# A change to a kernel

A Trainium2 kernel in raw Bass. Each change is traced through the code before it is run; then its result is given, and at the end why.

## The inputs

From the reference program:

~~~python
D_MODEL = 1024
BATCH = 1
SEQ = 1024
DEPTH = 2
N_HEADS = 8
HEAD_DIM = 64
ATT_WIDTH = N_HEADS * HEAD_DIM
POOL_GROUPS = 4
POOL_WIDTH = D_MODEL - ATT_WIDTH
POOL_GROUP_DIM = POOL_WIDTH // POOL_GROUPS
POOL_WINDOWS = (2, 4, 8, 16)
MIX_WIDTH = ATT_WIDTH + POOL_WIDTH
IN_WIDTH = 3 * ATT_WIDTH + POOL_WIDTH
DILATED_BRANCHES = ((128, 1), (512, 4), (2048, 16))
ROT_DIM = HEAD_DIM // 4
ROPE_THETA = 500000.0
N_EXPERT_GROUPS = 4
EXPERTS_PER_GROUP = 4
N_EXPERTS = N_EXPERT_GROUPS * EXPERTS_PER_GROUP
TOP_K_IN_GROUP = 2
D_EXPERT = D_MODEL // 4
RMS_EPS = 1e-6
NEG_INF = -1e30
kernel_name = "hybrid_dilated_attn_pool_hiermoe"
_drawn_inputs = setup_inputs
def setup_inputs(seed: int = 0) -> dict:
    key = jax.random.key(seed)
    ks = jax.random.split(key, 16)
    f32 = jnp.float32
    nrm = lambda k, shape: jax.random.normal(k, shape, dtype=f32)
    return {
        "x": nrm(ks[0], (BATCH, SEQ, D_MODEL)),
        "norm1_gain": 1.0 + 0.02 * nrm(ks[1], (DEPTH, D_MODEL)),
        "w_in": nrm(ks[2], (DEPTH, D_MODEL, IN_WIDTH)) * D_MODEL ** -0.5,
        "q_norm_gain": 1.0 + 0.02 * nrm(ks[3], (DEPTH, HEAD_DIM)),
        "k_norm_gain": 1.0 + 0.02 * nrm(ks[4], (DEPTH, HEAD_DIM)),
        "w_pool": nrm(ks[5], (DEPTH, POOL_GROUPS, POOL_GROUP_DIM, POOL_GROUP_DIM)) * POOL_GROUP_DIM ** -0.5,
        "pool_scale": 1.0 + 0.02 * nrm(ks[6], (DEPTH, POOL_WIDTH)),
        "w_out": nrm(ks[7], (DEPTH, MIX_WIDTH, D_MODEL)) * MIX_WIDTH ** -0.5,
        "norm2_gain": 1.0 + 0.02 * nrm(ks[8], (DEPTH, D_MODEL)),
        "w_group": nrm(ks[9], (DEPTH, D_MODEL, N_EXPERT_GROUPS)) * D_MODEL ** -0.5,
        "b_group": 0.01 * nrm(ks[10], (DEPTH, N_EXPERT_GROUPS)),
        "w_router": nrm(ks[11], (DEPTH, D_MODEL, N_EXPERTS)) * D_MODEL ** -0.5,
        "b_router": 0.01 * nrm(ks[12], (DEPTH, N_EXPERTS)),
        "w_gate": nrm(ks[13], (DEPTH, N_EXPERTS, D_MODEL, D_EXPERT)) * D_MODEL ** -0.5,
        "w_up": nrm(ks[14], (DEPTH, N_EXPERTS, D_MODEL, D_EXPERT)) * D_MODEL ** -0.5,
        "w_down": nrm(ks[15], (DEPTH, N_EXPERTS, D_EXPERT, D_MODEL)) * D_EXPERT ** -0.5,
    }
def setup_inputs(seed=0):
    import zlib
    import numpy as np
    out = dict(_drawn_inputs(seed))
    spreads = {}
    factors = {'q_norm_gain': 6.743, 'k_norm_gain': 8.0, 'b_group': 2.873, 'b_router': 4.261}
    for name, (base, spread) in spreads.items():
        noise = np.random.default_rng([zlib.crc32(name.encode()), seed]).standard_normal(out[name].shape)
        drawn = base * np.exp(spread * noise) if base else spread * noise
        out[name] = __import__('jax').numpy.asarray(drawn.astype(out[name].dtype))
    for name, factor in factors.items():
        out[name] = (out[name] * factor).astype(out[name].dtype)
    return out
~~~

## The kernel

This version passes the check below. Parts that the changes do not touch are left out, as marked.

~~~python
import math
from contextlib import ExitStack
import numpy as np
import concourse.bass as bass
from concourse import mybir
P = 128
DEPTH, SEQ, D = 2, 1024, 1024
HEADS, HD = 8, 64
ATT = HEADS * HD
NG, GD = 4, 128
POOL_WINDOWS = (2, 4, 8, 16)
BRANCHES = ((128, 1), (512, 4), (2048, 16))
ROT, THETA = HD // 4, 500000.0
EG, EPG = 4, 4
NE, FE = EG * EPG, 256
EPS = 1e-6
NEG = -1e30
T = SEQ // P
K = D // P
PAIRS = HEADS // 2
BLOCKS = (2 * SEQ - NE) // P + NE
# ... lines 22 to 34 left out
G1, G2, PSC = 0, K, 2 * K
ROWS_A = HEADS * T
GQK = 2 * K + NG
BIAS_R = GQK + 2 * HD
NPAR = BIAS_R + NR
RING = 3
SLOTS = 4
# ... lines 42 to 59 left out
    for at, table in zip((C_COS, C_SIN), both):
# ... lines 61 to 70 left out
def trunk(nc, x, norm1_gain, w_in, q_norm_gain, k_norm_gain, w_pool, pool_scale, w_out,
# ... lines 72 to 75 left out
    ds = bass.ds
    ctx = ExitStack()
    with ctx:
        def sb(name, shape, dt=f32):
            return ctx.enter_context(nc.sbuf_tensor(name, shape, dt))
        def sem(name):
# ... lines 82 to 87 stand in the diff
        AT_U = AT_V + T * ATT
        AT_K = AT_U + NG * (PAD + SEQ)
        AT_Q = AT_K + 4 * SEQ
        big_start = -(-nc.sbuf_base // 32) * 32
        big = sb("big", [P, AT_Q + 4 * SEQ])
        def part(name, at, size):
            return nc.alloc_sbuf_tensor_at(name, [P, size], f32r, offset=big_start + 4 * at)[:, :]
        W = big[:, 0:AT_V].rearrange("p (c k n) -> p c k n", c=4, k=K)
        v_r = big[:, AT_V:AT_U]
        uT = big[:, AT_U:AT_K].rearrange("p (g s) -> p g s", g=NG)
        kT_r = big[:, AT_K:AT_Q]
        qT_r = big[:, AT_Q:AT_Q + 4 * SEQ]
        arena_start = -(-nc.sbuf_base // 32) * 32
        AT_A = (arena_start - big_start) // 4
        A = sb("arena", [P, 8192])
# ... lines 103 to 105 left out
        par = sb("par", [P, NPAR])
# ... lines 107 to 111 left out
        block_e = sb("block_e", [P, 32], i32)
        start_i = sb("start_i", [P, NE + 1], i32)
        ps = ctx.enter_context(nc.psum_tensor("ps", [P, 8, 512], f32))
        qT = qT_r[:, :].rearrange("p (a s) -> p a s", a=PAIRS)
        kT = kT_r[:, :].rearrange("p (a s) -> p a s", a=PAIRS)
        attT, poolT = qT, kT
        v = v_r[:, :].rearrange("p (t c) -> p t c", t=T)
        u_flat = big[:, AT_U:AT_U + K * 512]
        gate_bits = A[:, 7680:7680 + 6 * T].bitcast(i32).rearrange("p (k c) -> p k c", k=3)
# ... lines 121 to 127 stand in the diff
        HALF_IN = K * 512 // 2
        w_o = [W[:, h, :, :] for h in range(2)]
        w_o_lo = [part(f"w_o_lo{h}", h * K * 512, K * 512) for h in range(2)]
        w_o_hi = [part(f"w_o_hi{h}", (2 + h) * K * 512, K * 512) for h in range(2)]
        cat_hi = [part(f"cat_hi{i}", AT_V + i * D, D).rearrange("p (k n) -> p k n", n=P) for i in range(2)]
        cat_lo = [part(f"cat_lo{i}", AT_V + (2 + i) * D, D).rearrange("p (k n) -> p k n", n=P) for i in range(2)]
        par_rows = kT_r[0:DEPTH * GQK, 0:P]
        AT_E, E_GU, E_ALL = AT_V // 2, K * 2 * FE, K * 2 * FE + 2 * D
# ... lines 136 to 140 left out
        def ring(at, size, n=2, inner=None):
# ... lines 142 to 155 left out
        att = kT_r.rearrange("p (a t c) -> p a t c", a=PAIRS, c=P)
        prT = ring(3072, SEQ, inner=P)
        pr = ring(5120, SEQ) + [A[:, 2048:3072]]
        xs2 = ring(2048, D)
        h2T = ring(4096, D, inner=P)
        in_row = A[:, 4096:5120].bitcast(f16).rearrange("p (c r) -> p c r", r=P)
        in_block = A[:, 5120:5376].bitcast(f16).rearrange("p (c b) -> p c b", b=32)
# ... lines 163 to 170 stand in the diff
        low = cst[:, C_LOW:C_LOW + P]
        ones = cst[:, C_ONE:C_ONE + P]
# ... lines 173 to 180 left out
        win_split = sem("win_split")
# ... lines 182 to 212 left out
        op_done = sem("op_done")
        x_upd = sem("x_upd")
        sd2 = sem("sd2")
        xs2_ready = sem("xs2_ready")
        xt2_done = sem("xt2_done")
        h2T_ready = sem("h2T_ready")
        rt_done = sem("rt_done")
        logits = sem("logits")
        ge_ready = sem("ge_ready")
        ge_exp = sem("ge_exp")
        dm_ready = sem("dm_ready")
        dm_exp = sem("dm_exp")
        onehots = sem("onehots")
        ranks = sem("ranks")
        located = sem("located")
        listed = sem("listed")
        rows_known = sem("rows_known")
        routed = sem("routed")
        gate_parts = sem("gate_parts")
        gates_listed = sem("gates_listed")
        y_whole = sem("y_whole")
        x_whole = sem("x_whole")
# ... lines 235 to 240 stand in the diff
        a_t_done = sem("a_t_done")
        aT_ready = sem("aT_ready")
        dn_done = sem("dn_done")
        y0_ready = sem("y0_ready")
        y1_ready = sem("y1_ready")
        rows_t = sem("rows_t")
        rows_in = sem("rows_in")
        s_passed = sem("s_passed")
        def upto(l, per_layer, n):
            return l * per_layer + n + BIAS
# ... lines 251 to 257 left out
        s_wout = [sem(f"s_wout{c}") for c in range(2)]
        s_wpool = sem("s_wpool")
        s_tok = [sem(f"s_tok{i}") for i in range(2)]
# ... lines 261 to 266 stand in the diff
        USES = [(BLOCKS + RING - 1 - i) // RING for i in range(RING)]
        class Chain:
            def __init__(self, eng, s):
                self.eng, self.s, self.n = eng, s, 0
            def link(self, ins):
                ins.then_inc(self.s, 1)
# ... lines 273 to 300 left out
        def first(t):
            return isinstance(t, int) and t == 0
        def last(t, n):
            return isinstance(t, int) and t == n - 1
        def spread(ap, n):
            return ap.unsqueeze(2).to_broadcast([ap.shape[0], ap.shape[1], n])
        places, at = {}, 6656
# ... lines 308 to 315 left out
        at = 0
# ... lines 317 to 322 left out
        def R(name, inner=None):
# ... lines 324 to 327 left out
        def _(sp):
            sp.sem_inc(w_loaded, BIAS)
            sp.dma_start(xr[:, 0, :], x[0, 0:P, :]).then_inc(s_x[0], 16)
# ... lines 331 to 334 left out
            def load_in(l, i, c):
                win = w_in[ds(l, 1), :, :].rearrange("a (k p) n -> p (a k) n", p=P)
                for g in range(2):
                    k = slice(g * K // 2, (g + 1) * K // 2)
                    sp.dma_start(raw_in[i][:, k, :], win[:, k, c * 512:(c + 1) * 512]).then_inc(s_win[i][g], 16)
            load_in(0, 1, 2)
            sp.dma_start(cst[:, C_ID + P:C_ALL], consts[:, C_ID + P:C_ALL]).then_inc(s_cst, 16)
            for l in range(DEPTH):
                for src, at, n in ((q_norm_gain, GQK, HD), (k_norm_gain, GQK + HD, HD), (b_group, BIAS_R, EG),
                                   (b_router, BIAS_R + EG, NE)):
                    sp.dma_start(par_all[:, l, at:at + n], src[l, :].partition_broadcast(P)).then_inc(s_par, 16)
            sp.wait_ge(s_ms, 2)
            with sp.Fori(0, DEPTH) as l:
                wout = w_out[ds(l, 1), :, :].rearrange("a (k p) n -> p (a k) n", p=P)
# ... lines 349 to 354 stand in the diff
                    .then_inc(s_wpool, 16)
                with sp.If(l > 0):
                    sp.wait_ge(x_whole, upto(l, 1, 0))
                    sp.sem_inc(s_passed, 1)
                    for t in range(2):
                        sp.dma_start(xr[:, t, :], out[t * P:(t + 1) * P, :]).then_inc(s_again[t], 16)
# ... lines 361 to 363 left out
                    for i in range(RING):
                        sp.wait_ge(s_xg[i], l * (16 * USES[i]))
                        sp.sem_inc(s_passed, 1)
                    sp.wait_ge(s_add, upto_added(l, 0))
                    sp.sem_inc(s_passed, 1)
                    for t in range(2, T):
                        sp.dma_start(xr[:, t, :], out[t * P:(t + 1) * P, :]).then_inc(s_again[t], 16)
                    for t in range(2, T):
                        sp.wait_ge(s_again[t], l * 16)
                        sp.sem_inc(x_ready, 1)
# ... lines 374 to 379 stand in the diff
                    sp.dma_start(w_o[h], wout[:, :, h * 512:(h + 1) * 512]).then_inc(s_wout[h], 16)
                def load_expert(e, slot):
                    at = e + l * NE
                    for w, c in ((w_gate, 0), (w_up, FE)):
                        sp.dma_start(w_gu[slot][:, :, c:c + FE],
                                     w.rearrange("l e (k p) f -> p (l e) k f", p=P)[:, ds(at, 1), :, :]
                                     .rearrange("p a k f -> p (a k) f")).then_inc(s_w[slot], 16)
                    sp.dma_start(w_dn[slot],
                                 w_down.rearrange("l e (k p) f -> p (l e) k f", p=P)[:, ds(at, 1), :, :]
                                 .rearrange("p a k f -> p (a k) f")).then_inc(s_w[slot], 16)
                def report(slot, use):
# ... lines 391 to 402 stand in the diff
                report(0, 0)
                sp.wait_ge(routed, upto(l, 1, 1))
                sp.sem_inc(s_passed, 1)
                with sp.Fori(1, NE // SLOTS) as g:
                    for i in range(SLOTS):
                        e, slot = g * SLOTS + i, (i + 2) % SLOTS
                        ended = sp.value_load(start_i[0:1, ds(e - SLOTS + 1, 1)], min_val=0, max_val=BLOCKS)
                        sp.wait_ge(dn_done, upto(l, BLOCKS, ended))
# ... lines 411 to 416 stand in the diff
            nc.gpsimd.memset(st[:, 159:160], EPS).then_inc(s_ms, 1)
            nc.gpsimd.memset(start_i[:, :], BLOCKS).then_inc(s_ms, 1)
# ... lines 419 to 424 left out
            pool.dma_start(xr[:, 1, :], x[0, P:2 * P, :]).then_inc(s_x[1], 16)
            pool.wait_ge(s_win[1][1], 16)
            for t in range(2, T):
                pool.dma_start(xr[:, t, :], x[0, t * P:(t + 1) * P, :]).then_inc(s_x[t], 16)
# ... lines 429 to 438 left out
            with pool.Fori(0, DEPTH) as l:
# ... lines 440 to 448 left out
                def pool_group(g):
# ... lines 450 to 463 left out
                    ins = nc.gpsimd.tensor_tensor(out=u[:, PAD:], in0=src[:, PAD:], in1=u[:, PAD:],
# ... lines 465 to 487 left out
                def load_rows(j, slot, m):
                    if not first(j):
                        pool.wait_ge(xtm_done, upto(l, BLOCKS, j - RING + 1))
                        pool.wait_ge(s_xg[slot], l * (16 * USES[slot]) + 16 * m)
                        pool.sem_inc(s_passed, 1)
# ... lines 493 to 495 left out
                def add_rows(j):
                    pool.wait_ge(y_whole, upto(l, BLOCKS, j + 1))
                    pool.sem_inc(s_passed, 1)
                    pool.indirect_dma_start(
                        out=out, out_offset=bass.IndirectOffsetOnAxis(ap=row_dst[:, j:j + 1], axis=0),
                        in_=y[j % RING], in_offset=None, compute_op=ALU.add).then_inc(s_add, 16)
                pool.wait_ge(s_base, (l + 1) * (16 * T))
                pool.sem_inc(s_passed, 1)
                for j in range(BLOCKS):
                    load_rows(j, j % RING, j // RING)
# ... lines 506 to 509 left out
            pool.wait_ge(s_add, upto_added(DEPTH, 0))
        @block.scalar
# ... lines 512 to 518 stand in the diff
            for g in range(2):
                k = slice(g * K // 2, (g + 1) * K // 2)
                a_.dma_start(raw_in[0][:, k, :], w_in[0, :, 0:512].rearrange("(k p) n -> p k n", p=P)[:, k, :])\
# ... lines 522 to 524 left out
            def square_x(l, t, par_):
# ... lines 526 to 530 left out
                sc.activation(st[:, 2 + par_:3 + par_], st[:, par_:par_ + 1], ACT.Sqrt,
                              bias=eps, scale=1.0 / D).then_inc(sd1, 1)
            def in_high(l, i):
                raw = raw_in[i].rearrange("p k n -> p (k n)")
                for g in range(2):
                    c = slice(g * HALF_IN, (g + 1) * HALF_IN)
                    a_.wait_ge(s_win[i][g], l * 16 + 16)
                    sc.activation(w_in_hi[i % 2][:, c], raw[:, c], ACT.Copy).then_inc(win_top, 1)
            def first_gain(l):
                sc.activation(par[:, G1:G1 + K], par_flat[:, ds(l * NPAR + G1, K)], ACT.Copy).then_inc(gain_in, 1)
# ... lines 541 to 550 left out
            with a_.Fori(0, DEPTH) as l:
# ... lines 552 to 641 left out
                def store_tokens(t, par_):
                    a_.wait_ge(xs2_ready, upto(l, T, t + 1))
                    a_.dma_start(token_rows[ds(t * P, P), :], xs2[par_]).then_inc(s_tok[par_], 16)
                    a_.dma_start(out[ds(t * P, P), :], xr[:, t, :]).then_inc(s_base, 16)
                def cat_high(t, par_):
                    if not first(t):
                        a_.wait_ge(op_done, upto(l, T, t - 1))
                    sc.activation(cat_hi[par_][:, 0:4, :], attT[:, :, ds(t * P, P)], ACT.Copy)
                    sc.activation(cat_hi[par_][:, 4:8, :], poolT[:, :, ds(t * P, P)], ACT.Copy).then_inc(cat_top, 1)
# ... lines 651 to 654 left out
                def out_act(t, par_, m):
# ... lines 656 to 660 left out
                    ch.link(sc.activation(junk2, xr[:, t, :], ACT.Square, accum_out=st[:, par_:par_ + 1]))
                    sc.activation(st[:, 2 + par_:3 + par_], st[:, par_:par_ + 1], ACT.Sqrt,
                                      bias=eps, scale=1.0 / D).then_inc(sd2, 1)
                steps(a_, T, out_act, ch)
                store_tokens(T - 1, (T - 1) % 2)
                a_.wait_ge(ge_ready, upto(l, 1, 1))
# ... lines 667 to 673 stand in the diff
                    sc.activation(y[slot][:, 512:1024], ps[:, 5, :], ACT.Copy).then_inc(y1_ready, 1)
                    a_.wait_ge(y0_ready, upto(l, BLOCKS, t + 1))
                    a_.wait_ge(y1_ready, upto(l, BLOCKS, t + 1))
                    if not first(t):
# ... lines 678 to 685 stand in the diff
                    sc.activation(aT, ps[:, 3, 0:FE].rearrange("p (k c) -> p k c", c=P), ACT.Copy).then_inc(aT_ready, 1)
                def maybe_down(t, slot, m):
# ... lines 688 to 693 stand in the diff
                    with a_.Else():
                        a_.sem_inc(y1_ready, 1)
                        a_.sem_inc(y_whole, 1)
                def maybe_act(t, slot, m):
                    with a_.If(used > t):
                        moe_act(t, slot, m)
                    with a_.Else():
# ... lines 701 to 713 stand in the diff
                    in_high(l + 1, 1)
        @block.vector
        def _(dve):
            ve = nc.vector
# ... lines 718 to 724 stand in the diff
                ch.link(ve.tensor_scalar(tmp, ss, scale, EPS, ALU.mult, ALU.add))
                ch.link(ve.reciprocal(r, sd))
                ch.link(ve.tensor_tensor(out=tmp, in0=tmp, in1=r, op=ALU.mult))
                ch.link(ve.tensor_tensor(out=tmp, in0=tmp, in1=r, op=ALU.mult))
                ch.link(ve.tensor_scalar(tmp, tmp, -0.5, 1.5, ALU.mult, ALU.add))
                ch.link(ve.tensor_tensor(out=r, in0=tmp, in1=r, op=ALU.mult))
            def times_gain(dst, gain, banks, waited):
                for h in range(2):
                    ins = ve.tensor_tensor(out=dst[:, 4 * h:4 * h + 4, :],
                                           in0=ps[:, banks + h, :].rearrange("p (a c) -> p a c", c=P),
                                           in1=spread(gain[:, 4 * h:4 * h + 4], P), op=ALU.mult)
                ins.then_inc(waited, 1)
            def norm_x(l, t, par_):
# ... lines 738 to 741 left out
                ve.tensor_scalar(xs, xr[:, t, :], r, None, ALU.mult).then_inc(xs_ready, 1)
            def norm_x_again(l, t):
                dve.wait_ge(xt_done, upto(l, 2 * T, T + t))
                dve.sem_inc(s_passed, 1)
                ch.link(ve.tensor_copy(st[:, 7:8], st[:, ds(128 + t, 1)]))
                ve.tensor_scalar(xs, xr[:, t, :], st[:, 7:8], None, ALU.mult).then_inc(xs_ready, 1)
            def gain1(l, n, par_):
                dve.wait_ge(xt_done, upto(l, 2 * T, n + 1))
                hi, lo = hT_hi[par_], hT_lo[par_]
                for h in range(2):
                    ins = ve.tensor_tensor(out=hi[:, 4 * h:4 * h + 4, :],
# ... lines 753 to 755 left out
                for k in range(K):
                    ins = ve.scalar_tensor_tensor(out=lo[:, k, :], in0=ps[:, k // 4, (k % 4) * P:(k % 4 + 1) * P],
# ... lines 758 to 760 left out
            def in_low(l, i, halves=range(2)):
                raw = raw_in[i].rearrange("p k n -> p (k n)")
                for g in halves:
                    c = slice(g * HALF_IN, (g + 1) * HALF_IN)
                    dve.wait_ge(win_top, upto(l, 8, 2 * i + g + 1))
                    ve.tensor_tensor(out=w_in_lo[i % 2][:, c], in0=raw[:, c],
                                     in1=w_in_hi[i % 2][:, c].bitcast(f32), op=ALU.subtract).then_inc(win_split, 1)
# ... lines 768 to 827 left out
            with dve.Fori(0, DEPTH) as l:
# ... lines 829 to 845 left out
                def mask(m):
                    n, i, b = m % 16, m % T, m % 2
                    nk = (i + 1) * P
                    if m >= 3:
                        j = m - 3
                        if j % T >= 4:
                            dve.wait_ge(pt1_done, upto(l, 8 * PAIRS, 4 * (j // T) + j % T - 3))
                        else:
                            dve.wait_ge(pt0_done, upto(l, ROWS_A, j + 1))
                    dve.wait_ge(s_done, upto(l, ROWS_A, m + 1))
                    dve.sem_inc(s_passed, 1)
                    ve.tensor_tensor_reduce(
                        out=pr[m % 3][:, 0:nk], in0=ps[:, 2 * b:2 * b + 2, :].rearrange("p a c -> p (a c)")[:, 0:nk],
                        in1=cst[:, C_MASK + SEQ - nk:C_MASK + SEQ], scale=-1.0, scalar=3.0e38, op0=ALU.add,
                        op1=ALU.min, accum_out=st[:, 64 + n:65 + n]).then_inc(sm_ready, 1)
                def half_evac(m):
                    i, b = m % T, m % 2
                    dve.wait_ge(pt1_done, upto(l, 8 * PAIRS, 4 * (m // T) + i - 3))
                    if m >= 2:
                        dve.wait_ge(pv_done, upto(l, ROWS_A, m - 1))
                    ve.tensor_copy(prT[b][:, 4:i + 1, :], ps[:, 5, 0:(i - 3) * P]
                                   .rearrange("p (a c) -> p a c", c=P)).then_inc(pt1_ev, 1)
                def over_sum(hd):
                    p, a = hd // 2, hd % 2
                    den, r = st[:, 80 + T * a:80 + T * (a + 1)], st[:, 112 + T * a:112 + T * (a + 1)]
                    dve.wait_ge(p_ready, upto(l, ROWS_A, T * hd + T))
                    ch.link(ve.reciprocal(r, den))
                    dve.wait_ge(pv_done, upto(l, ROWS_A, T * hd + T))
                    ve.tensor_tensor(out=att[:, p, :, HD * a:HD * (a + 1)],
                                     in0=ps[:, 6 + a, :].rearrange("p (t c) -> p t c", c=HD),
                                     in1=spread(r, HD), op=ALU.mult).then_inc(o_ev, 1)
                ch.restart()
                mask(0)
# ... lines 879 to 888 stand in the diff
                        q_and_k_low(p, 1, 2 * p + 1)
                    if n == 11 and p < PAIRS - 1:
                        q_and_k_low(p + 1, 0, 2 * p + 2)
                over_sum(HEADS - 1)
                for n in range(2 * NG):
                    g, h = n // 2, n % 2
                    dve.wait_ge(pm_done, upto(l, 2 * NG, n + 1))
                    ve.tensor_scalar(poolT[:, g, 512 * h:512 * h + 512], ps[:, n % 4, :],
                                         par[:, PSC + g:PSC + g + 1], None, ALU.mult).then_inc(poolT_ready, 1)
                ch.restart()
                def add_bias(t, par_):
                    dve.wait_ge(rt_done, upto(l, T, t + 1))
                    ve.tensor_tensor(out=R("lg", NR)[:, ds(t, 1), :],
                                         in0=ps[:, 6 + par_, 0:NR].unsqueeze(1),
# ... lines 903 to 909 stand in the diff
                        ins = ve.tensor_tensor(out=cat_lo[par_][:, c:c + 4, :], in0=src[:, :, ds(t * P, P)],
# ... lines 911 to 916 stand in the diff
                    if not first(t):
                        gain2(t - 1, 1 - par_)
                    dve.wait_ge(op_done, upto(l, T, t + 1))
                    ve.tensor_tensor(out=xr[:, t, :], in0=ps[:, 2 * par_:2 * par_ + 2, :].rearrange("p a c -> p (a c)"),
                                         in1=xr[:, t, :], op=ALU.add).then_inc(x_upd, 1)
                    dve.wait_ge(sd2, upto(l, T, t + 1))
# ... lines 923 to 929 stand in the diff
                gain2(T - 1, (T - 1) % 2)
                add_bias(T - 1, (T - 1) % 2)
# ... lines 932 to 934 left out
                dsc = desc.unsqueeze(1).to_broadcast([P, T, 4])
# ... lines 936 to 978 left out
                big = R("tmp")[:, 0:NE * T].rearrange("p (e t) -> p e t", t=T)
                tt(big, spread(R("cnt"), T), cst[:, C_THR:C_THR + T].unsqueeze(1).to_broadcast([P, NE, T]), ALU.is_gt)
                ch.link(ve.tensor_reduce(R("te"), big, AX.X, ALU.add))
                big = R("tmp")[:, 0:NE * NE].rearrange("p (e f) -> p e f", f=NE)
# ... lines 983 to 1006 left out
                dve.wait_ge(listed, upto(l, 1, 1))
                ve.tensor_scalar(row_tok[:, :], ps[:, 2, 0:32], -1.0, 0.0, ALU.add, ALU.max).then_inc(rows_known, 1)
                ch.link(ve.tensor_copy(start_i[:, 0:NE], R("start")))
                ch.link(ve.tensor_tensor(out=start_i[:, NE:NE + 1], in0=R("start")[:, NE - 1:NE],
                                         in1=R("te")[:, NE - 1:NE], op=ALU.add))
                big = R("tmp3").rearrange("p (j e) -> p j e", e=NE)
                tt(big, cst[:, C_JJ:C_JJ + 32].unsqueeze(2).to_broadcast([P, 32, NE]),
                   R("start").unsqueeze(1).to_broadcast([P, 32, NE]), ALU.is_ge)
                ch.link(ve.tensor_reduce(R("bef"), big, AX.X, ALU.add))
# ... lines 1016 to 1021 stand in the diff
                ve.tensor_scalar(gate_bits[:, 0, :], bits, 0x7FF, None, ALU.bitwise_and)
                ve.tensor_scalar(gate_bits[:, 1, :], bits, 11, 0x7FF, ALU.logical_shift_right, ALU.bitwise_and)
# ... lines 1024 to 1027 left out
                for k in range(3):
                    ins = ve.tensor_tensor(out=in_gate[:, :, k, :], in0=R("tmp3", 32), in1=spread(parts[:, k, :], 32),
                                           op=ALU.mult)
                ins.then_inc(gate_parts, 1)
                ch.link(ve.tensor_scalar(R("spare"), ps[:, 2, 0:32], 0.0, None, ALU.is_equal))
                tt(R("spare"), R("spare"), cst[:, C_SPARE:C_SPARE + 32], ALU.mult)
                ch.link(ve.scalar_tensor_tensor(out=row_dst[:, :], in0=ps[:, 2, 0:32], scalar=-1.0, in1=R("spare"),
# ... lines 1035 to 1042 stand in the diff
                    ve.tensor_copy(y[slot][:, 0:512], ps[:, 4, :]).then_inc(y0_ready, 1)
                rows_evac(0)
                dve.wait_ge(gates_listed, upto(l, 1, 1))
                ch.link(ve.tensor_copy(list_bits[:, :, :].rearrange("p k b -> p (k b)"), ps[:, 7, 0:96]))
                ch.link(ve.scalar_tensor_tensor(out=list_bits[:, 1, :], in0=list_bits[:, 2, :], scalar=11,
# ... lines 1048 to 1060 stand in the diff
                    with dve.If(used > t):
                        y_evac(t, slot, m)
                        dve.wait_ge(a_ready, upto(l, BLOCKS, t + 1))
                        if not last(t, BLOCKS):
                            dve.wait_ge(xgT_ready, upto(l, BLOCKS, t + 2))
                        dve.wait_ge(y0_ready, upto(l, BLOCKS, t + 1))
                        dve.sem_inc(s_passed, 1)
                    with dve.Else():
                        dve.sem_inc(y0_ready, 1)
                def maybe_dve(t, slot, m):
                    with dve.If(used > t):
                        moe_dve(t, slot, m)
                    with dve.Else():
# ... lines 1074 to 1084 stand in the diff
                    in_low(l + 1, 1)
                    norm_x(l + 1, 1, 1)
                    gain1(l + 1, 1, 1)
                    dve.wait_ge(params, upto(l + 1, 1, 1))
                    norm_qk(l + 1, 0, 0, 0)
                ch.restart()
        @block.tensor
# ... lines 1092 to 1098 stand in the diff
            te.transpose(ps[:, 7, 0:DEPTH * GQK], par_rows, ident[0:DEPTH * GQK, 0:DEPTH * GQK]).then_inc(rows_t, 1)
            def transposes(bank, srcs):
                for i, src in enumerate(srcs):
                    ins = te.transpose(ps[:, bank + i // 4, (i % 4) * P:(i % 4 + 1) * P], src, ident)
                return ins
            def cols(ap, n):
                return [ap[:, i * P:(i + 1) * P] for i in range(n)]
            with pe.Fori(0, DEPTH) as l:
# ... lines 1107 to 1109 left out
                def z(par_, i, split):
                    hi = w_in_hi[i].rearrange("p (k n) -> p k n", k=K)
                    lo = w_in_lo[i].rearrange("p (k n) -> p k n", k=K)
                    for k in range(K):
                        if split is not None and k % (K // 2) == 0:
                            pe.wait_ge(win_split, upto(l, 8, 2 * split + k // (K // 2) + 1))
                        for n, (a, b) in enumerate(((hT_hi, hi), (hT_hi, lo), (hT_lo, hi))):
                            ins = te.matmul(ps[:, 2 + 2 * par_ + i, :], a[par_][:, k, :], b[:, k, :],
                                            start=k == 0 and n == 0, stop=k == K - 1 and n == 2)
                    ins.then_inc(z_done, 1)
# ... lines 1120 to 1157 left out
                def scores(m):
# ... lines 1159 to 1164 left out
                    for c in range(0, nk, 512):
# ... lines 1166 to 1168 left out
                        ins = te.matmul(ps[:, 2 * b + c // 512, 0:w], q_parts[a][:, i * P:(i + 1) * P],
# ... lines 1170 to 1180 left out
                def probs_v(m):
# ... lines 1182 to 1187 left out
                    for j in range(i + 1):
                        ins = te.matmul(ps[:, 6 + hd % 2, i * HD:(i + 1) * HD], prT[b][:, j, :],
# ... lines 1190 to 1221 left out
                def project(par_, h):
                    hi = w_o_hi[h].rearrange("p (k n) -> p k n", k=K)
                    lo = w_o_lo[h].rearrange("p (k n) -> p k n", k=K)
                    for k in range(K):
                        for n, (a, b) in enumerate(((cat_hi, hi), (cat_hi, lo), (cat_lo, hi))):
                            ins = te.matmul(ps[:, 2 * par_ + h, :], a[par_][:, k, :], b[:, k, :],
# ... lines 1228 to 1234 left out
                def router(t, par_):
                    pe.wait_ge(h2T_ready, upto(l, T, t + 1))
                    for k in range(K):
                        ins = te.matmul(ps[:, 6 + par_, 0:P], h2T[par_][:, k, :],
# ... lines 1239 to 1263 left out
                te.matmul(ps[:, 1, 0:T * NE], ones, R("M"), start=True, stop=True).then_inc(ranks, 1)
                for k in range(2):
                    pe.wait_ge(located, upto(l, 2, k + 1))
                    for c in range(k * T, (k + 1) * T):
                        ins = te.matmul(ps[:, 2, 0:32], in_row[:, c, :], in_block[:, c, :],
                                        start=c == 0, stop=c == 2 * T - 1)
                ins.then_inc(listed, 1)
                def xtm(t, slot, m):
                    pe.wait_ge(s_xg[slot], l * (16 * USES[slot]) + 16 * (m + 1))
                    if first(t):
                        pe.wait_ge(routed, upto(l, 1, 1))
                    else:
                        pe.wait_ge(xgT_ready, upto(l, BLOCKS, t))
                    transposes(0, cols(xg[slot], K)).then_inc(xtm_done, 1)
                def weights(t):
# ... lines 1279 to 1289 stand in the diff
                    if not first(t):
                        pe.wait_ge(y0_ready, upto(l, BLOCKS, t))
                        pe.wait_ge(y1_ready, upto(l, BLOCKS, t))
                    pe.sem_inc(s_passed, 1)
                    at = weights(t)
                    for h in range(2):
                        for k in range(2):
                            ins = te.matmul(ps[:, 4 + h, :], aT[:, k, :], big[:, ds(at + (E_GU + k * D + 512 * h), 512)],
# ... lines 1298 to 1315 stand in the diff
                        down(t - 1)
                    pe.wait_ge(a_ready, upto(l, BLOCKS, t + 1))
                    transposes(3, cols(act, 2)).then_inc(a_t_done, 1)
                def maybe_down(t):
                    with pe.If(used > t):
                        down(t)
                        if not last(t, BLOCKS):
                            pe.wait_ge(xtm_done, upto(l, BLOCKS, t + 2))
                        pe.wait_ge(dn_done, upto(l, BLOCKS, t + 1))
                        pe.sem_inc(s_passed, 1)
                    with pe.Else():
                        pe.sem_inc(dn_done, 1)
                def maybe_pe(t, slot, m):
                    with pe.If(used > t):
# ... lines 1330 to 1335 stand in the diff
                        pe.sem_inc(a_t_done, 1)
                steps(pe, BLOCKS, moe_pe, ring=RING, sure=SURE, maybe=maybe_pe)
                maybe_down(BLOCKS - 1)
_INS = ["x", "norm1_gain", "w_in", "q_norm_gain", "k_norm_gain", "w_pool", "pool_scale", "w_out", "norm2_gain",
# ... lines 1340 to 1352 left out
~~~

## The check

Each version is built for the chip and then run in the instruction-level simulator with its race detector on. The run must end, and the outputs must be finite and agree with the reference within bounds. A version can fail by a data race, a semaphore race, a deadlock, NaN or inf, wrong values, a read of memory that it has not written, or a refusal by the build. The simulator fills memory that was never written with NaN and refuses most reads of bytes that still belong to an earlier tile.

## Change 1, to the kernel above

~~~diff
--- before.py
+++ after.py
@@ -82,6 +82,7 @@
             return ctx.enter_context(nc.semaphore(name))
         ctx.enter_context(nc.allow_non_contiguous_dma(reason="small parameters, once"))
         token_rows = nc.dram_tensor("token_rows", (SEQ, D), f32, kind="Internal").ap()
+        xr_start = -(-nc.sbuf_base // 32) * 32
         xr = sb("x_res", [P, T, D])
         PAD = 16
         AT_V = 4 * K * 512
@@ -121,7 +122,7 @@
         list_bits = A[:, 7744:7840].bitcast(i32).rearrange("p (k b) -> p k b", k=3)
         list_gate = A[:, 7840:7872]
         row_dst = A[:, 7872:7904].bitcast(i32)
-        raw_in = [W[:, 1, :, :], W[:, 3, :, :], kT_r.rearrange("p (k n) -> p k n", k=K),
+        raw_in = [u_flat.rearrange("p (k n) -> p k n", k=K), W[:, 3, :, :], kT_r.rearrange("p (k n) -> p k n", k=K),
                   u_flat.rearrange("p (k n) -> p k n", k=K)]
         w_in_hi = [part(f"w_in_hi{i}", 2 * i * K * 512, K * 512) for i in range(2)]
         w_in_lo = [part(f"w_in_lo{i}", (2 * i + 1) * K * 512, K * 512) for i in range(2)]
@@ -163,8 +164,14 @@
         in_gate = A[:, 5376:6144].bitcast(f16).rearrange("p (c k b) -> p c k b", k=3, b=32)
         junk2 = A[:, 6144:6656].bitcast(bf16)
         xg = [xr[:, 2 + i, :] for i in range(RING)]
-        xgT = A[:, 3072:4096].rearrange("p (k n) -> p k n", n=P)
-        sg, act = A[:, 4096:4352], A[:, 4352:4608]
+        xgT_hi = nc.alloc_sbuf_tensor_at("xgT_hi", [P, D], f32r, offset=xr_start)[:, :].rearrange("p (k n) -> p k n", n=P)
+        xgT_lo = nc.alloc_sbuf_tensor_at("xgT_lo", [P, D], f32r, offset=xr_start + 4 * D)[:, :].rearrange("p (k n) -> p k n", n=P)
+        HALF_GU = K * 2 * FE // 2
+        gu_hi = [part(f"gu_hi{i}", at, HALF_GU) for i, at in enumerate((0, 2 * HALF_GU, AT_A))]
+        gu_lo = [part(f"gu_lo{i}", at + HALF_GU, HALF_GU) for i, at in enumerate((0, 2 * HALF_GU, AT_A))]
+        gain2_row = A[:, 0:D]
+        experts = big[:, :]
+        sg, act = A[:, 7904:8160], A[:, 4352:4608]
         aT = A[:, 4608:4864].rearrange("p (k n) -> p k n", n=P)
         y = [xr[:, 2 + RING + i, :] for i in range(RING)]
         ident = cst[:, C_ID:C_ID + P]
@@ -235,6 +242,10 @@
         w_loaded = sem("w_loaded")
         xtm_done = sem("xtm_done")
         xgT_ready = sem("xgT_ready")
+        xg_top = sem("xg_top")
+        gu_top = sem("gu_top")
+        gu_split = sem("gu_split")
+        gu_half = sem("gu_half")
         gu_done = sem("gu_done")
         silu_done = sem("silu_done")
         a_ready = sem("a_ready")
@@ -261,6 +272,7 @@
         s_w = [sem(f"s_w{i}") for i in range(SLOTS)]
         s_xg = [sem(f"s_xg{i}") for i in range(RING)]
         s_base, s_add = sem("s_base"), sem("s_add")
+        s_gain2 = sem("s_gain2")
         s_again = [sem(f"s_again{t}") for t in range(T)]
         s_ms = sem("s_ms")
         s_dve, s_act, s_pool = sem("s_dve"), sem("s_act"), sem("s_pool")
@@ -349,6 +361,7 @@
                 with sp.If(l > 0):
                     used = sp.value_load(start_i[0:1, NE:NE + 1], min_val=2 * SEQ // P, max_val=BLOCKS)
                     sp.wait_ge(dn_done, upto(l, BLOCKS, used - BLOCKS))
+                    sp.wait_ge(gu_split, upto(l, 2 * BLOCKS, 0))
                     load_in(l, 1, 2)
                 sp.wait_ge(pm_done, upto(l, 2 * NG, 0))
                 sp.dma_start(wpool[:, :, :], w_pool[ds(l, 1), :, :, :].rearrange("a g c e -> c (a g) e"))\
@@ -374,6 +387,7 @@
                 sp.wait_ge(rows_t, 1)
                 sp.wait_ge(x_ready, upto(l, T, T))
                 load_in(l, 2, 1)
+                sp.wait_ge(win_split, upto(l, 8, 2))
                 load_in(l, 3, 3)
                 sp.wait_ge(z_done, upto(l, 4 * T, 4 * T - 1))
                 for h in range(2):
@@ -391,12 +405,12 @@
                     sp.wait_ge(s_w[slot], l * (48 * (NE // SLOTS)) + 48 * (use + 1))
                     sp.sem_inc(w_loaded, 1)
                 sp.wait_ge(pm_done, upto(l, 2 * NG, 2 * NG))
+                sp.dma_start(gain2_row, norm2_gain[ds(l, 1), :].to_broadcast([P, D])).then_inc(s_gain2, 16)
                 sp.wait_ge(cat_ready, upto(l, T, T))
                 load_expert(0, 2)
                 load_expert(1, 3)
                 report(2, 0)
                 sp.wait_ge(op_done, upto(l, T, T))
-                load_in((l + 1) % DEPTH, 0, 0)
                 load_expert(2, 0)
                 report(3, 0)
                 load_expert(3, 1)
@@ -411,6 +425,10 @@
                         load_expert(e, slot)
                         report((slot - 1) % SLOTS, g if i else g - 1)
                 report(1, NE // SLOTS - 1)
+                with sp.If(l < DEPTH - 1):
+                    ended = sp.value_load(start_i[0:1, NE - 3:NE - 2], min_val=0, max_val=BLOCKS)
+                    sp.wait_ge(dn_done, upto(l, BLOCKS, ended))
+                    load_in((l + 1) % DEPTH, 0, 0)
         @block.gpsimd
         def _(pool):
             ch = Chain(pool, s_pool)
@@ -512,7 +530,7 @@
         def _(a_):
             sc = nc.scalar
             for s in (params, q_high_in, k_high_in, win_top, gain_in, sd1, sqz_done, sdz, cat_top, v_copied, u_copied, t_evac, p_ready, pt0_ev, at_ev, sd2,
-                      ge_exp, dm_exp, silu_done, aT_ready, y1_ready, y_whole, x_whole):
+                      ge_exp, dm_exp, silu_done, aT_ready, y1_ready, y_whole, x_whole, xg_top, gu_top):
                 a_.sem_inc(s, BIAS)
             for s in s_tok:
                 a_.sem_inc(s, 1)
@@ -667,7 +685,17 @@
                 sc.activation(R("ee"), R("ge"), ACT.Exp).then_inc(ge_exp, 1)
                 a_.wait_ge(dm_ready, upto(l, 1, 1))
                 sc.activation(R("e2"), R("dm"), ACT.Exp).then_inc(dm_exp, 1)
-                in_high(l + 1, 0)
+                def gu_high(t, slot, h):
+                    e = a_.value_load(block_e[0:1, ds(t, 1)], min_val=0, max_val=NE - 1)
+                    a_.wait_ge(w_loaded, upto(l, NE, e + 1))
+                    a_.sem_inc(s_passed, 1)
+                    at = ((e + 2) % SLOTS) * E_ALL + AT_E
+                    sc.activation(gu_hi[(2 * slot + h) % 3], experts[:, ds(at + h * HALF_GU, HALF_GU)],
+                                  ACT.Copy).then_inc(gu_top, 1)
+                def rows_high(t):
+                    a_.wait_ge(xtm_done, upto(l, BLOCKS, t + 1))
+                    sc.activation(xgT_hi, ps[:, 0:2, :].rearrange("p a (k n) -> p (a k) n", n=P), ACT.Copy)\
+                        .then_inc(xg_top, 1)
                 def moe_down(t, slot, m):
                     a_.wait_ge(dn_done, upto(l, BLOCKS, t + 1))
                     a_.wait_ge(y_whole, upto(l, BLOCKS, t + 2 - RING))
@@ -678,8 +706,16 @@
                         a_.wait_ge(s_add, upto_added(l, t))
                     a_.sem_inc(y_whole, 1)
                 def moe_act(t, slot, m):
+                    if not last(t, BLOCKS):
+                        gu_high(t + 1, (slot + 1) % RING, 0)
+                        a_.wait_ge(gu_half, upto(l, BLOCKS, t + 1))
+                        a_.sem_inc(s_passed, 1)
+                        gu_high(t + 1, (slot + 1) % RING, 1)
                     a_.wait_ge(gu_done, upto(l, BLOCKS, t + 1))
                     sc.activation(sg, ps[:, 2, 0:FE], ACT.Silu).then_inc(silu_done, 1)
+                    if not last(t, BLOCKS):
+                        a_.wait_ge(xgT_ready, upto(l, BLOCKS, t + 1))
+                        rows_high(t + 1)
                     if not first(t):
                         moe_down(t - 1, *before(slot, m))
                     a_.wait_ge(a_t_done, upto(l, BLOCKS, t + 1))
@@ -688,6 +724,9 @@
                     with a_.If(used > t):
                         a_.wait_ge(silu_done, upto(l, BLOCKS, t + 1))
                         a_.wait_ge(aT_ready, upto(l, BLOCKS, t + 1))
+                        if not last(t, BLOCKS):
+                            a_.wait_ge(gu_split, upto(l, 2 * BLOCKS, 2 * t + 4))
+                            a_.wait_ge(xg_top, upto(l, BLOCKS, t + 2))
                         moe_down(t, slot, m)
                         a_.wait_ge(s_add, upto_added(l, t + 1))
                         a_.sem_inc(x_whole, 1)
@@ -701,13 +740,25 @@
                         maybe_down(t - 1, *before(slot, m))
                         a_.sem_inc(silu_done, 1)
                         a_.sem_inc(aT_ready, 1)
+                        if not last(t, BLOCKS):
+                            a_.sem_inc(gu_top, 2)
+                            a_.sem_inc(xg_top, 1)
                 a_.wait_ge(routed, upto(l, 1, 1))
                 a_.sem_inc(s_passed, 1)
                 used = a_.value_load(start_i[0:1, NE:NE + 1], min_val=2 * SEQ // P, max_val=BLOCKS)
+                for h in range(2):
+                    gu_high(0, 0, h)
+                for i in range(2):
+                    a_.wait_ge(s_tok[i], (l + 1) * (16 * (T // 2)) + 1)
+                    a_.sem_inc(s_passed, 1)
+                a_.wait_ge(s_base, (l + 1) * (16 * T))
+                a_.sem_inc(s_passed, 1)
+                rows_high(0)
                 steps(a_, BLOCKS, moe_act, ring=RING, sure=SURE, maybe=maybe_act)
                 maybe_down(BLOCKS - 1, (BLOCKS - 1) % RING, (BLOCKS - 1) // RING)
                 with a_.If(l < DEPTH - 1):
                     ch.restart()
+                    in_high(l + 1, 0)
                     sc.activation(st[:, 158:159], eps, ACT.Sqrt)
                     square_x(l + 1, 0, 0)
                     first_gain(l + 1)
@@ -718,7 +769,7 @@
             ch = Chain(dve, s_dve)
             for s in (staged, win_split, xs_ready, hT_ready, var_ready, zqk_free, qk_ready, sm_ready, pt1_ev, o_ev,
                       poolT_ready, cat_ready, x_upd, xs2_ready, h2T_ready, logits, ge_ready, dm_ready, onehots, located, rows_known, routed,
-                      xgT_ready, a_ready, y0_ready, gate_parts):
+                      xgT_ready, a_ready, y0_ready, gate_parts, gu_split):
                 dve.sem_inc(s, BIAS)
             ch.link(ve.memset(wr_all[:, DEPTH * K * NR:], 0.0))
             def rsqrt(ss, sd, r, tmp, scale):
@@ -879,10 +930,10 @@
                 mask(1)
                 for m in range(ROWS_A):
                     p, n = m // 16, m % 16
+                    if m + 2 < ROWS_A:
+                        mask(m + 2)
                     if m % T >= 4:
                         half_evac(m)
-                    if m + 2 < ROWS_A:
-                        mask(m + 2)
                     if m >= T and m % T == 1:
                         over_sum(m // T - 1)
                     if n == 3:
@@ -903,7 +954,7 @@
                                          in1=par[:, BIAS_R:BIAS_R + NR].unsqueeze(1), op=ALU.add).then_inc(logits, 1)
                 def gain2(t, par_):
                     dve.wait_ge(xt2_done, upto(l, T, t + 1))
-                    times_gain(h2T[par_], par[:, G2:G2 + K], 4, h2T_ready)
+                    ve.tensor_copy(h2T[par_], ps[:, 4:6, :].rearrange("p a (k n) -> p (a k) n", n=P)).then_inc(h2T_ready, 1)
                 def cat_low(t, par_):
                     dve.wait_ge(cat_top, upto(l, T, t + 1))
                     for c, src in ((0, attT), (4, poolT)):
@@ -911,6 +962,7 @@
                                                in1=cat_hi[par_][:, c:c + 4, :].bitcast(f32), op=ALU.subtract)
                     ins.then_inc(cat_ready, 1)
                 cat_low(0, 0)
+                dve.wait_ge(s_gain2, l * 16 + 16)
                 def out_dve(t, par_, m):
                     if not last(t, T):
                         cat_low(t + 1, 1 - par_)
@@ -923,7 +975,8 @@
                     r = st[:, 8 + par_:9 + par_]
                     rsqrt(st[:, par_:par_ + 1], st[:, 2 + par_:3 + par_], r, st[:, 6:7], 1.0 / D)
                     dve.wait_ge(s_tok[par_], l * (16 * (T // 2)) + 16 * m + 1)
-                    ve.tensor_scalar(xs2[par_], xr[:, t, :], r, None, ALU.mult).then_inc(xs2_ready, 1)
+                    ve.scalar_tensor_tensor(out=xs2[par_], in0=xr[:, t, :], scalar=r, in1=gain2_row,
+                                            op0=ALU.mult, op1=ALU.mult).then_inc(xs2_ready, 1)
                     if not first(t):
                         add_bias(t - 1, 1 - par_)
                 steps(dve, T, out_dve, ch)
@@ -1016,6 +1069,16 @@
                 ve.tensor_scalar(block_e[:, :], R("bef"), -1.0, None, ALU.add).then_inc(routed, 1)
                 dve.wait_ge(routed, upto(l, 1, 1))
                 dve.sem_inc(s_passed, 1)
+                def gu_low(t, slot, h):
+                    dve.wait_ge(gu_top, upto(l, 2 * BLOCKS, 2 * t + h + 1))
+                    dve.sem_inc(s_passed, 1)
+                    e = dve.value_load(block_e[0:1, ds(t, 1)], min_val=0, max_val=NE - 1)
+                    at = ((e + 2) % SLOTS) * E_ALL + AT_E
+                    i = (2 * slot + h) % 3
+                    ve.tensor_tensor(out=gu_lo[i], in0=experts[:, ds(at + h * HALF_GU, HALF_GU)],
+                                     in1=gu_hi[i].bitcast(f32), op=ALU.subtract).then_inc(gu_split, 1)
+                for h in range(2):
+                    gu_low(0, 0, h)
                 dve.wait_ge(s_base, (l + 1) * (16 * T))
                 dve.sem_inc(s_passed, 1)
                 bits = gate_w[:, :, :].rearrange("p k t -> p (k t)").bitcast(i32)
@@ -1035,8 +1098,9 @@
                                                 op0=ALU.add, op1=ALU.add))
                 used = dve.value_load(start_i[0:1, NE:NE + 1], min_val=2 * SEQ // P, max_val=BLOCKS)
                 def rows_evac(t):
-                    dve.wait_ge(xtm_done, upto(l, BLOCKS, t + 1))
-                    times_gain(xgT, par[:, G2:G2 + K], 0, xgT_ready)
+                    dve.wait_ge(xg_top, upto(l, BLOCKS, t + 1))
+                    ve.tensor_tensor(out=xgT_lo, in0=ps[:, 0:2, :].rearrange("p a (k n) -> p (a k) n", n=P),
+                                     in1=xgT_hi.bitcast(f32), op=ALU.subtract).then_inc(xgT_ready, 1)
                 def y_evac(t, slot, m):
                     dve.wait_ge(dn_done, upto(l, BLOCKS, t + 1))
                     dve.wait_ge(y_whole, upto(l, BLOCKS, t + 2 - RING))
@@ -1048,13 +1112,15 @@
                                                 in1=list_bits[:, 1, :], op0=ALU.logical_shift_left, op1=ALU.bitwise_or))
                 ch.link(ve.scalar_tensor_tensor(out=list_gate[:, :].bitcast(i32), in0=list_bits[:, 1, :], scalar=11,
                                                 in1=list_bits[:, 0, :], op0=ALU.logical_shift_left, op1=ALU.bitwise_or))
-                in_low(l + 1, 0)
                 def moe_dve(t, slot, m):
                     if not last(t, BLOCKS):
-                        rows_evac(t + 1)
+                        for h in range(2):
+                            gu_low(t + 1, (slot + 1) % RING, h)
                     dve.wait_ge(silu_done, upto(l, BLOCKS, t + 1))
                     ve.scalar_tensor_tensor(out=act, in0=ps[:, 2, FE:2 * FE], scalar=list_gate[:, ds(t, 1)], in1=sg,
                                             op0=ALU.mult, op1=ALU.mult).then_inc(a_ready, 1)
+                    if not last(t, BLOCKS):
+                        rows_evac(t + 1)
                     if not first(t):
                         y_evac(t - 1, *before(slot, m))
                 def maybe_evac(t, slot, m):
@@ -1074,11 +1140,13 @@
                         maybe_evac(t - 1, *before(slot, m))
                         if not last(t, BLOCKS):
                             dve.sem_inc(xgT_ready, 1)
+                            dve.sem_inc(gu_split, 2)
                         dve.sem_inc(a_ready, 1)
                 steps(dve, BLOCKS, moe_dve, ring=RING, sure=SURE, maybe=maybe_dve)
                 maybe_evac(BLOCKS - 1, (BLOCKS - 1) % RING, (BLOCKS - 1) // RING)
                 ch.restart()
                 with dve.If(l < DEPTH - 1):
+                    in_low(l + 1, 0)
                     norm_x(l + 1, 0, 0)
                     dve.wait_ge(gain_in, upto(l + 1, 1, 1))
                     gain1(l + 1, 0, 0)
@@ -1092,7 +1160,7 @@
         def _(pe):
             te = nc.tensor
             for s in (xt_done, z_done, tqk_done, s_done, pt0_done, pt1_done, pv_done, at_done, pm_done,
-                      op_done, xt2_done, rt_done, ranks, listed, gates_listed, xtm_done, gu_done, a_t_done, dn_done):
+                      op_done, xt2_done, rt_done, ranks, listed, gates_listed, xtm_done, gu_done, gu_half, a_t_done, dn_done):
                 pe.sem_inc(s, BIAS)
             pe.wait_ge(s_id, 16)
             pe.wait_ge(s_rows, 3 * 16)
@@ -1279,11 +1347,18 @@
                     e = pe.value_load(block_e[0:1, ds(t, 1)], min_val=0, max_val=NE - 1)
                     pe.wait_ge(w_loaded, upto(l, NE, e + 1))
                     return ((e + 2) % SLOTS) * E_ALL + AT_E
-                def gate_up(t):
-                    at = weights(t)
+                def gate_up(t, slot):
                     for k in range(K):
-                        ins = te.matmul(ps[:, 2, :], xgT[:, k, :], big[:, ds(at + k * 2 * FE, 2 * FE)],
-                                        start=k == 0, stop=k == K - 1)
+                        h = k // (K // 2)
+                        if k % (K // 2) == 0:
+                            pe.wait_ge(gu_split, upto(l, 2 * BLOCKS, 2 * t + h + 1))
+                        c = slice(k % (K // 2) * 2 * FE, (k % (K // 2) + 1) * 2 * FE)
+                        hi, lo = gu_hi[(2 * slot + h) % 3][:, c], gu_lo[(2 * slot + h) % 3][:, c]
+                        for n, (a, b) in enumerate(((xgT_hi, hi), (xgT_hi, lo), (xgT_lo, hi))):
+                            ins = te.matmul(ps[:, 2, :], a[:, k, :], b, start=k == 0 and n == 0,
+                                            stop=k == K - 1 and n == 2)
+                        if k == K // 2 - 1:
+                            ins.then_inc(gu_half, 1)
                     ins.then_inc(gu_done, 1)
                 def down(t):
                     pe.wait_ge(aT_ready, upto(l, BLOCKS, t + 1))
@@ -1298,18 +1373,22 @@
                                             start=k == 0, stop=k == 1)
                     ins.then_inc(dn_done, 1)
                 xtm(0, 0, 0)
-                pe.wait_ge(gate_parts, upto(l, 1, 1))
-                for c in range(2 * T):
-                    ins = te.matmul(ps[:, 7, 0:96], in_row[:, c, :], in_gate[:, c, :, :].rearrange("p k b -> p (k b)"),
-                                    start=c == 0, stop=c == 2 * T - 1)
-                ins.then_inc(gates_listed, 1)
                 used = pe.value_load(start_i[0:1, NE:NE + 1], min_val=2 * SEQ // P, max_val=BLOCKS)
+                def list_gates():
+                    pe.wait_ge(gate_parts, upto(l, 1, 1))
+                    for c in range(2 * T):
+                        ins = te.matmul(ps[:, 7, 0:96], in_row[:, c, :],
+                                        in_gate[:, c, :, :].rearrange("p k b -> p (k b)"),
+                                        start=c == 0, stop=c == 2 * T - 1)
+                    ins.then_inc(gates_listed, 1)
                 def moe_pe(t, slot, m):
                     pe.wait_ge(xgT_ready, upto(l, BLOCKS, t + 1))
                     if not first(t):
                         pe.wait_ge(a_ready, upto(l, BLOCKS, t))
                     pe.sem_inc(s_passed, 1)
-                    gate_up(t)
+                    gate_up(t, slot)
+                    if first(t):
+                        list_gates()
                     if not last(t, BLOCKS):
                         xtm(t + 1, *after(slot, m))
                     if not first(t):
@@ -1330,6 +1409,7 @@
                         moe_pe(t, slot, m)
                     with pe.Else():
                         maybe_down(t - 1)
+                        pe.sem_inc(gu_half, 1)
                         pe.sem_inc(gu_done, 1)
                         if not last(t, BLOCKS):
                             pe.sem_inc(xtm_done, 1)
~~~

### Trace

1. Hunks in order.
- `xr_start` is the byte base of `x_res`.
- `raw_in[0]` moves from W[:,1] (big 4096:8192) to `u_flat` (20480:24576).
- `xgT_hi`/`xgT_lo` alias xr rows 0 and 1. `gu_hi`/`gu_lo` give three buffers: big 0:4096, big 4096:8192 and A[0:4096]. `gain2_row` is A[0:1024], and `sg` moves to A[7904:8160].
- New semaphores: `xg_top`, `gu_top`, `gu_split`, `gu_half`, `s_gain2`.
- SP gains waits on `gu_split` and `win_split`, gains the gain load, and moves `load_in(.., 0, 0)` to the layer's end.
- ACT gains `gu_high` and `rows_high`; `in_high(l+1,0)` moves to the end.
- DVE swaps `mask(m+2)` with `half_evac(m)`, folds the gain into `xs2`, gains `gu_low`, splits the rows, and moves `in_low`.
- PE issues three matmuls per k; `list_gates` moves behind `gate_up(0)`; Else branches gain increments.

2. Sizes. HALF_GU = 8*512/2 = 2048. Buffer 2 is hi A[0:2048], lo A[2048:4096]. AT_E = 8192 and E_ALL = 6144, so the expert slots are 8192:14336, 14336:20480, 20480:26624 and 26624:32768. The big tensor ends at 32832. Buffers 0 and 1 stay below 8192, clear of the slots.

3. Rotation: `(2*slot+h)%3` gives t=0: 0,1; t=1: 2,0; t=2: 1,2; t=3 (slot 0): 0,1. May `gu_high(t+1, .., 0)` overwrite the previous user, half 1 of t-1? ACT passed `gu_done` for t-1 in `moe_act(t-1)`. Half 1 of t+1 replaces half 0 of t, and ACT waits `gu_half` at t+1 first. DVE's lo write follows `gu_top`, so it inherits both waits.

4. Counts. `gu_split`: 2 up front plus 2 for each of BLOCKS-1 trips, in either branch, gives 2*BLOCKS. `gu_top` is the same. `xg_top`: 1 + (BLOCKS-1). `gu_half`: one per block in both branches. The layer offsets in `upto` match.

5. Row buffers. `rows_high(0)` overwrites xr row 0, whose stores to `out` must be over; ACT waits `s_base` at (l+1)*16*T first. `rows_high(t+1)` follows `gu_done` t+1, so gate_up(t) no longer reads xgT_hi. `rows_evac(t+1)` follows `silu_done` t+1. Banks 0 and 1 go PE, ACT (`xtm_done`), DVE (`xg_top`), then PE again (`xgT_ready`), never two at once.

6. Bank 2. DVE reads ps[:,2,0:32] for `spare` and `row_dst` before `rows_evac(0)`, and gate_up(0) waits `xgT_ready` 1. That is ordered. `list_gates` reads `in_row` A[4096:5120]; `act` A[4352:4608] is written only after DVE's `gates_listed` wait. `sg` is written after `gu_done` 1, possibly during `list_gates`, but at 7904 it misses `in_row` and `row_dst` (7872:7904).

7. Raw input 0 in slot 2: the last expert there is 12. SP waits `dn_done` up to start[13], the end of expert 12. `load_in(l,3,3)` reuses u_flat after `win_split` 2, meaning both halves of input 0 are split. The speculative split of block `used` reads expert 15 in slot 1 (14336:18432), overlapping raw_in[1] (12288:16384); `sp.wait_ge(gu_split, upto(l, 2 * BLOCKS, 0))` orders it. `in_high(l+1,0)` writes 0:4096 after ACT's wait `2 * t + 4`.

8. Deadlock in prefetch? ACT at moe_act(t) wants w_loaded for e of block t+1, which needs dn_done up to start[e-2]. PE can reach dn_done = t without further ACT work. Only two neighbouring experts without a block would make that t+1; here every expert takes at least one block, so there are none.

9. The mask swap: `mask(m+2)` needs `s_done` m+3. It hangs if PE's scores(m+2) stands behind probs_v(m). The order of PE's attention loop is left out, so this stays unsettled.

10. Buffer 2 at its first use. ACT, in order: `gu_high(0,0,h)` twice, the s_tok and s_base waits, `rows_high(0)` (xtm_done 1), then at once `gu_high(1, 1, 0)`, index 2, writing A[0:2048]. Its own waits are `w_loaded` and earlier ACT waits: `routed`, `s_base`, `xtm_done` 1. What does DVE do after `routed`? Two gu_low passes of 2048 elements, the s_base wait, the bits, then `in0=R("tmp3", 32)` three times into in_gate, then `R("spare")`. Where do these R regions lie?

11. The tables: `places, at = {}, 6656`, later `at = 0`, then `def R`. The first range is taken to end by 7680, where `gate_bits` begins, so it holds at most 1024 words. Printed sizes: lg 160, tmp at least NE*NE = 256, tmp3 32*16 = 512, M 128. That is 1056 already, before ge, ee, cnt, start, bef, spare and the one-hots. So part of the scratch must live elsewhere, and the restart `at = 0` points at A[0:..]. The big temporaries are the natural tenants, since lg is written while `gain2_row` is live. The exact table is left out, so tmp3's place is inferred.

12. Does any line order tmp3's last read before ACT's write? `gate_parts` and `gates_listed` reach PE and DVE only. `xtm_done` 1 comes from PE after `routed` and s_xg, with nothing from DVE's later work. `gu_half` is waited after gu_high(1,..,0). So no printed edge exists. ACT's two 2048-element copies also start before DVE's two subtracts, so ACT tends to arrive while DVE is still building gates.

13. New operands: ACT and DVE read PSUM and write SBUF; the DVE subtracts have at most one PSUM input, as the Trainium skill's PSUM page requires. `gain2` drops the gain, and `xs2`, hence token_rows, now carries it, so router and experts see it once.

14. Weighing: the rotation, rows, banks and counts close. The open fault is ACT's first write of A[0:2048] against DVE's scratch reads of tmp3, unordered in the printed lines and resting on the inferred placement. The unseen PE order at the mask swap is a lesser risk. The forecast is a data race in the SBUF arena, with moderate confidence.

Verdict before the run: it fails with a data race (chance of passing: 42 in 100).

### Result

The version passed the check. It also gave the right result on a Trainium2 chip.

## Why change 1 passed

A near version failed with a data race:

~~~text
RaceCondition: Single-core race (core 0)
WRITE(arena) without proper synchronization with prior op READ(arena) which is PE instruction #2364, but this WRITE is only synchronized with PE instructions through #2363.
Prior Instruction I-9125 :  PE Matmult wait:S[gate_parts]>=R[PE_tmp_9040] out=[dt.float32@ps_set+3584:[[4096, 128], [1, 96]]] in=[dt.float16@arena_set+10752:[[16384, 128], [1, 96]], dt.float16@arena_set+8192:[[16384, 128], [1, 128]]] start_tensor_calc=True stop_tensor_calc=False tile_size=(128, 128) tile_position=(0, 0) 
[cut]
~~~

From that version to this one:

~~~diff
--- before.py
+++ after.py
@@ -172,5 +172,5 @@
         gain2_row = A[:, 0:D]
         experts = big[:, :]
-        sg, act = A[:, 4096:4352], A[:, 4352:4608]
+        sg, act = A[:, 7904:8160], A[:, 4352:4608]
         aT = A[:, 4608:4864].rearrange("p (k n) -> p k n", n=P)
         y = [xr[:, 2 + RING + i, :] for i in range(RING)]
~~~

The place most easily broken is the scratch of the first block. `list_gates()` now runs on PE after `gate_up(t, slot)`, so its reads of `in_row` (`A[:, 4096:5120]`) come after the matmul that carries `gu_done`. ACT waits only for `gu_done` before it writes `sg`, so that wait no longer covers those reads. The line that keeps this right is `sg, act = A[:, 7904:8160], A[:, 4352:4608]`: `sg` starts where `row_dst` ends and misses `in_row`.

The near version kept `sg` at `A[:, 4096:4352]`. The message names a matmul waiting on `gate_parts` that reads float16 offsets 8192 and 10752, which are words 4096 (`in_row`) and 5376 (`in_gate`). The write is ordered only through PE #2363, one short of #2364. The printed part of the message does not name the writer. The only line that differs moves `sg`, and the only printed write of `sg` is ACT's Silu, so that is the write that raced; #2363 is then the last matmul of `gate_up(0)`, the one that carries `gu_done`.

`act` may stay inside `in_row`, because DVE waits `gates_listed` before its first block. Before change 1, `sg` at 4096 was safe because the gate listing preceded `gate_up(0)` on PE and matmuls complete in program order, as the Trainium skill's TensorE page states. The rule is from the code and the message: a wait covers nothing that PE issues after the increment. The version also gave the right result on the chip.

The trace in hindsight. The forecast was wrong. Step 11 is the false step: "so tmp3's place is inferred". It added `lg`, `tmp`, `tmp3` and `M` to 1056 words, more than the 1024 from 6656 to 7680, and let `tmp3` be the one placed low.

Only scratch still read after `routed` could race with `gu_high(1, 1, 0)`, since ACT waits `routed` first. In the printed lines that is chiefly `tmp3` (32*16 = 512 words) and `spare` (32), which fit in the 1024 together. `tmp` and `M` are last used before `routed` in the printed lines and could lie at A[0:] safely. Splitting the names by last read would have shown that the sum proves nothing about `tmp3`. The placement itself is in lines left out, so steps 10 and 12 showed a missing edge but no shared bytes.

Step 6 was right and held the real risk: it saw that `sg` may be written during `list_gates` and closed it by address. Step 14 did not name it. The mask order of step 9 produced no fault in the run.

To carry over. When a group of matmuls is moved behind the one that signals a semaphore, list every buffer whose overwrite was guarded by that semaphore and compare its words with what the moved group reads. Before calling scratch reuse a race, separate the regions by last read relative to the writer's wait.
